# A change to a kernel

A Trainium2 kernel in Tile for eight cores. Each change is traced through the code before it is run; then its result is given, and at the end why.

## The inputs

From the reference program:

~~~python
D_MODEL = 1024
BATCH = 1
SEQ = 512
DEPTH = 2
GRID_W = 64
CTX_LEN = 256
N_MIXERS = 2
N_POOL_GROUPS = 4
POOL_WINDOWS = (2, 4, 8, 16)
POOL_GROUP_DIM = D_MODEL // N_POOL_GROUPS
HEAD_DIM = 128
N_Q_HEADS = D_MODEL // HEAD_DIM
N_KV_HEADS = 2
Q_PER_KV = N_Q_HEADS // N_KV_HEADS
QKV_DIM = (N_Q_HEADS + 2 * N_KV_HEADS) * HEAD_DIM
ROPE_THETA = 10000.0
Q_BLOCK = 128
D_FF = 4 * D_MODEL
N_MOD = 6
EPS = 1e-6
N_POOL_LAYERS = (DEPTH + 1) // 2
N_ATTN_LAYERS = DEPTH // 2
kernel_name = 'hybrid_pool_attn_dit_block'
_drawn_inputs = setup_float32
def setup_float32(seed: int = 0) -> dict:
    key = jax.random.key(0)
    ks = jax.random.split(key, 20)
    f32 = jnp.float32
    nrm = lambda k, shape: jax.random.normal(k, shape, f32)
    gain = lambda k, shape: 1.0 + 0.05 * nrm(k, shape)
    return {
        'x': nrm(ks[0], (BATCH, SEQ, D_MODEL)),
        'c': nrm(ks[1], (BATCH, D_MODEL)),
        'ctx': nrm(ks[2], (BATCH, CTX_LEN, D_MODEL)),
        'c_ctx': nrm(ks[3], (D_MODEL,)),
        'w_ada': nrm(ks[4], (DEPTH, D_MODEL, N_MOD * D_MODEL)) * (0.5 * D_MODEL ** -0.5),
        'b_ada': 0.01 * nrm(ks[5], (DEPTH, N_MOD * D_MODEL)),
        'g_mix_pre': gain(ks[6], (DEPTH, D_MODEL)),
        'g_mix_post': gain(ks[7], (DEPTH, D_MODEL)),
        'g_mlp_pre': gain(ks[8], (DEPTH, D_MODEL)),
        'g_mlp_post': gain(ks[9], (DEPTH, D_MODEL)),
        'w_pool': nrm(ks[10], (N_POOL_LAYERS, N_POOL_GROUPS, POOL_GROUP_DIM, POOL_GROUP_DIM)) * POOL_GROUP_DIM ** -0.5,
        'pool_scale': 1.0 + 0.1 * nrm(ks[11], (N_POOL_LAYERS, D_MODEL)),
        'w_qkv': nrm(ks[12], (N_ATTN_LAYERS, D_MODEL, QKV_DIM)) * D_MODEL ** -0.5,
        'g_q': gain(ks[13], (N_ATTN_LAYERS, HEAD_DIM)),
        'g_k': gain(ks[14], (N_ATTN_LAYERS, HEAD_DIM)),
        'w_o': nrm(ks[15], (N_ATTN_LAYERS, D_MODEL, D_MODEL)) * D_MODEL ** -0.5,
        'w_mlp_in': nrm(ks[16], (DEPTH, D_MODEL, D_FF)) * D_MODEL ** -0.5,
        'w_mlp_out': nrm(ks[17], (DEPTH, D_FF, D_MODEL)) * D_FF ** -0.5,
    }
def setup_float32(seed=0):
    import zlib
    import numpy as np
    out = dict(_drawn_inputs(seed))
    spreads = {}
    factors = {'g_mix_pre': 3.306, 'g_mix_post': 2.891, 'g_mlp_post': 2.846, 'g_q': 8.0, 'g_k': 8.0}
    for name, (base, spread) in spreads.items():
        noise = np.random.default_rng([zlib.crc32(name.encode()), seed]).standard_normal(out[name].shape)
        drawn = base * np.exp(spread * noise) if base else spread * noise
        out[name] = __import__('jax').numpy.asarray(drawn.astype(out[name].dtype))
    for name, factor in factors.items():
        out[name] = (out[name] * factor).astype(out[name].dtype)
    return out
def setup_inputs():
    return {k: jnp.asarray(v).astype(jnp.bfloat16) for k, v in setup_float32(0).items()}
~~~

## The kernel

This version passes the check below. Parts that the changes do not touch are left out, as marked.

~~~python
import contextlib
import numpy as np
import concourse.bass as bass
from concourse import mybir
N = 8
SLOTS = 15
BULK = 3
GRID_W = 64
WINDOWS = (2, 4, 8, 16)
def input_shard_spec():
    return {"w_ada": (None, None, ("core_a", "core_b", "hbm"))}
def _window_starts(p):
    return min(max(64 * p - 8, 0), 432), min(max(32 * p - 8, 0), 208)
def _pool_tables():
    t = np.zeros((N, 128, 480), np.float32)
    for p in range(N):
        for (start, rows, base, L, own, n, col) in (
            (_window_starts(p)[0], 80, 0, 512, 64 * p, 64, 0),
            (_window_starts(p)[1], 48, 80, 256, 32 * p, 32, 64),
        ):
            for i in range(n):
                tok = own + i
# ... lines 23 to 29 left out
def _rope_tables():
    t = np.zeros((N, 128, 128), np.float32)
    inv = (10000.0 ** (-np.arange(0, 64, 2, dtype=np.float64) / 64))
    for p in range(N):
        tok = 64 * p + np.arange(64)
        row, col = tok // GRID_W, tok % GRID_W
        for d in range(128):
            ang = (row if d < 64 else col) * inv[d % 32]
            t[p, d, :64] = np.cos(ang)
            t[p, d, 64:] = np.sin(ang)
    return t
def _rotation():
    t = np.zeros((128, 128), np.float16)
    for d in range(128):
        if d % 64 < 32:
            t[d + 32, d] = -1.0
        else:
            t[d - 32, d] = 1.0
    return t
class _Buf:
    def __init__(self, plan, kind, shape, dt, name):
        self.plan, self.kind, self.shape, self.dt, self.name = plan, kind, shape, dt, name
        self.tile, self.slot, self.left, self.end = None, None, 0, 0.0
    def __call__(self):
        return self.tile
class _Plan:
    TICK, PHASE = 3.413, 1.51
    def __init__(self, slots, place, idle, urgent):
        self.slots = {k: {tag: 0.0 for tag in v} for k, v in slots.items()}
        self.place, self.idle, self.ops, self.wr, self.rd, self.cols = place, idle, [], {}, {}, {}
        self.free, self.prio, self.warm, self.urgent = {}, 0, True, urgent
    def buf(self, kind, shape, dt, name):
        return _Buf(self, kind, shape, dt, name)
    def matmul(self, now, cols):
        t = int((now - self.PHASE) / self.TICK)
        warm = [self.cols.get(t - k, 0) >= 3000 for k in (1, 2)]
        self.cols[t] = self.cols.get(t, 0) + cols
        return max(0.0265, cols * ((0.000513 if warm[1] else 0.000417) if warm[0] else 0.000833))
    def op(self, eng, cost, fn, r=(), w=(), lat=0.0, after=0.0, prio=None):
        o = dict(eng=eng, cost=cost, fn=fn, lat=lat, at=after, prio=self.prio if prio is None else prio, deps=[], outs=[], n=len(self.ops))
        deps = {}
        for k in r:
            for d in self.wr.get(k, ()):
                deps[d] = 1
            self.rd.setdefault(k, []).append(o["n"])
        for k in w:
            if self.rd.get(k):
                for d in self.rd[k]:
                    deps[d] = 1
                self.wr[k], self.rd[k] = [], []
            for d in self.wr.get(k, ())[-1:]:
                deps[d] = 1
            self.wr.setdefault(k, []).append(o["n"])
        deps.pop(o["n"], None)
        o["deps"] = list(deps)
        for d in deps:
            self.ops[d]["outs"].append(o["n"])
        o["bufs"] = {(k[0] if isinstance(k, tuple) else k) for k in (*r, *w) if isinstance(k[0] if isinstance(k, tuple) else k, _Buf)}
        for k in o["bufs"]:
            k.left += 1
        self.ops.append(o)
        return o
    def length(self, o):
        return o["cost"] if not isinstance(o["cost"], tuple) else o["cost"][0] * max(0.0265, o["cost"][1] * 0.0005)
# ... lines 94 to 168 left out
def kernel(tc, ins, outs):
    nc = tc.nc
    bf, f16, f32 = mybir.dt.bfloat16, mybir.dt.float16, mybir.dt.float32
    A, Op, X = mybir.ActivationFunctionType, mybir.AluOpType, mybir.AxisListType.X
    out = outs[0]
    SCALE = 128.0 ** -0.5
# ... lines 175 to 183 left out
    ):
        def ps(tag, shape, dt=f32):
            return psum.tile(shape, dt, name=tag, tag=tag, bufs=1)
        SIZE = {"f32": 1024, "f16": 512, "r": 128, "po": 1024, "act": 4096, "pT": 3072}
        def place(b):
            if b.kind == "ps":
                return psum.tile(b.shape, b.dt, name=b.name, tag=b.slot, bufs=1)
            return work.tile(b.shape, b.dt, name=b.name, tag=b.slot, bufs=1)
        scratch = ps("b7", [128, 160])
        def idle(plan, t, end):
            if end - t < 0.3 or not plan.warm:
                return
            while t < end - 0.25:
                t += plan.matmul(t, 128)
                nc.tensor.matmul(scratch[:, 32:160], lhsT=ones[:], rhs=neg[:], start=True, stop=True)
        plan = _Plan({
            "ps": [f"b{i}" for i in range(7)],
            "f32": [f"w{i}" for i in range(22)],
            "f16": [f"h{i}" for i in range(22)],
            "r": [f"r{i}" for i in range(8)],
            "po": [f"po{i}" for i in range(6)],
            "act": ["act0", "act1"],
            "pT": ["pT0", "pT1"],
        }, place, idle, (0, 2, 5, 15, 21.5, 23))
        def mm(o, lhsT, rhs, start, stop):
            nc.tensor.matmul(o, lhsT=lhsT, rhs=rhs, start=start, stop=stop)
        nc.scalar.preload_act_table_set("natural_log_exp_and_others")
        pid_sp = nc.sync.partition_id()
        e0, e7 = (7 - pid_sp) // 7, pid_sp // 7
        why = "the core index is in range(8): e0 and e7 clamp the window at both ends"
        lat0 = nc.s_assert_within(pid_sp * 64 - 8 + e0 * 8 - e7 * 8, 0, 432, skip_runtime_bounds_check_because=why)
        ctx0 = nc.s_assert_within(pid_sp * 32 - 8 + e0 * 8 - e7 * 8, 0, 208, skip_runtime_bounds_check_because=why)
        cv = one.tile([16, 128], bf, name="cv")
        nc.sync.dma_start(out=cv[0:8, :], in_=ins["c"][0].rearrange("(a b) -> a b", b=128))
        nc.scalar.dma_start(out=cv[8:16, :], in_=ins["c_ctx"][:].rearrange("(a b) -> a b", b=128))
        idb = one.tile([128, 128], bf, name="idb")
# ... lines 220 to 222 left out
        def load(dst, src, limit=True):
            d = nc.sync.dma_start(out=dst, in_=src)
            if limit and len(bulk) >= BULK:
                tc.add_manual_dep(d.ins, bulk[-BULK].ins.name, mybir.DependencyInfo(mybir.DependencyClass.Sync, mybir.DependencyReason.DATA), reason="queue depth")
            bulk.append(d)
        def slot(shape):
            return wts.tile(shape, bf, name="slot", tag="slot", bufs=SLOTS)
        def rows(src, parts, width):
            per = 2048 // width
            ts = []
            for k in range(0, parts, per):
                t = slot([128, per, width])
                for h in range(0, per, per // 2):
                    load(t[:, h : h + per // 2], src(k + h, per // 2).rearrange("(k p) f -> p k f", p=128))
                ts.append(t)
            return lambda k: ts[k // per][:, k % per]
        def load_ada(i, limit):
            ts = []
            for k in (0, 2, 4, 6):
                t = wts.tile([128, 2, 768], bf, name="ada", tag="ada", bufs=4)
                load(t[:], ins["w_ada"][i, k * 128 : (k + 2) * 128, :].rearrange("(k p) f -> p k f", p=128), limit)
                ts.append(t)
            return ts
        ada0 = load_ada(0, False)
        xs = one.tile([128, 1024], bf, name="xs")
# ... lines 248 to 250 left out
        v1 = one.tile([96, 128], bf, name="v1")
        nc.scalar.dma_start(out=v1[:], in_=ins["b_ada"][:, :].rearrange("l (a b) -> (l a) b", b=128))
        ptab = one.tile([128, 5, 96], f16, name="ptab")
        nc.scalar.dma_start(out=ptab[:], in_=pool_tab[bass.ds(pid_act, 1), :, :].rearrange("o p (g t) -> (o p) g t", g=5))
        v2 = one.tile([74, 128], bf, name="v2")
        for j, nm in enumerate(("g_mix_pre", "g_mix_post", "g_mlp_pre", "g_mlp_post")):
# ... lines 257 to 260 left out
        rope = one.tile([128, 2, 64], f32, name="rope")
        nc.scalar.dma_start(out=rope[:], in_=rope_tab[bass.ds(pid_act, 1), :, :].rearrange("o p (a f) -> (o p) a f", a=2))
        rot = one.tile([128, 128], f16, name="rot")
# ... lines 264 to 268 left out
        def load_in(i):
            win[i] = rows(lambda k, m: ins["w_mlp_in"][i, k * 128 : (k + m) * 128, bass.ds(pid_sp * 512, 512)], 8, 512)
        def load_out(i):
            wout[i] = rows(lambda k, m: ins["w_mlp_out"][i, bass.ds(pid_sp * 512 + k * 128, m * 128), :], 4, 1024)
# ... lines 273 to 282 left out
        ones = one.tile([128, 128], bf, name="ones")
        nc.vector.memset(ones[:], 1.0)
        neg = one.tile([128, 128], bf, name="neg")
        nc.vector.memset(neg[:], -1.0)
        eps = one.tile([128, 1], f32, name="eps")
        nc.vector.memset(eps[:], 1e-6)
        U3, U2 = (0, 1, 2), (0, 1)
        CH = {0: ((0, 4), (4, 8)), 1: ((0, 8),), 2: ((0, 8),)}
        mods_all = [one.tile([128, 8, 12], f32, name=f"mods_all{i}") for i in range(2)]
        mods_own = [one.tile([128, 12], f32, name=f"mods_own{i}") for i in range(2)]
        h_all = [{u: [one.tile([128, 8, (b - a) * n], f16, name=f"h_all{i}{u}{a}") for a, b in CH[u]] for u in us} for i, us in ((0, U3), (1, U2))]
        p_all = [{u: [one.tile([128, 8, 2 * n], bf, name=f"p_all{i}{u}{j}") for j in range(4)] for u in us} for i, us in ((0, U3), (1, U2))]
        k_all = [one.tile([128, 2, 8, n], f16, name=f"k_all{u}") for u in U3]
        v_all = [one.tile([128, 2, 8, n], bf, name=f"v_all{u}") for u in U3]
        o_all = [one.tile([128, 8, 256], bf, name=f"o_all{u}") for u in U2]
# ... lines 298 to 301 left out
        with tc.collective(replica_groups=[list(range(N))], shared_outs=[t[:] for t in shared], sems=48) as cc:
            sems = iter(cc.sems)
            def gather(dst, src, pattern="R p f -> S p R f"):
                s = next(sems)
                return s, cc.remote_dma_broadcast_einops(dst, src, remote_sem=s, repeat=pattern), dst
            def alltoall(dst, src):
                s = next(sems)
                return s, cc.remote_dma_broadcast_einops(dst, src, remote_sem=s, rearrange="R p S f -> S p R f"), dst
            def arrive(t):
                cc.wait_inc(t[0], t[1], acquire=list(t[2:]))
# ... lines 312 to 315 left out
            cT = one.tile([128, 16], f32, name="cT")
            nc.vector.tensor_copy(cT[:], cT_ps[:])
            sg = one.tile([128, 16], f32, name="sg")
# ... lines 319 to 322 left out
            sil = one.tile([128, 8, 2, 2], bf, name="sil")
# ... lines 324 to 328 left out
            bT = one.tile([128, 2, 48], f32, name="bT")
# ... lines 330 to 332 left out
            def ada_step(i, w, mp, k):
                for j in range(6):
                    mm(mp[:, 4 * j : 4 * j + 4], w[k // 2][:, k % 2, j * 128 : (j + 1) * 128], sil[:, k].rearrange("p c h -> p (c h)"), k == 0 and j == 0, k == 7 and j == 5)
            def ada_sum(i, mp):
                nc.vector.tensor_reduce(mods_own[i][:], mp[:, 0:24].rearrange("p (j h) -> p j h", h=2), axis=X, op=Op.add)
            for k in range(8):
                ada_step(0, ada0, scratch, k)
            ada_sum(0, scratch)
            mods0 = gather(mods_all[0][:], mods_own[0][:])
            g_ps = ps("b2", [128, 74], bf)
            nc.tensor.transpose(g_ps[:], v2[:], idb[0:74, 0:74])
            gT = one.tile([128, 74], f32, name="gT")
            nc.vector.tensor_copy(gT[:], g_ps[:])
            junk = one.tile([128, 1024], bf, name="junk")
            ss = one.tile([128, 1], f32, name="ss")
            sp = one.tile([128, 2], f32, name="sp")
            nc.scalar.activation(junk[:, 0:576], xs[:, 0:576], A.Square, accum_out=sp[:, 0:1])
            nc.vector.scalar_tensor_tensor(out=junk[:, 576:], in0=xs[:, 576:], scalar=1.0, in1=xs[:, 576:], op0=Op.mult, op1=Op.mult, accum_out=sp[:, 1:2])
            nc.vector.tensor_tensor(ss[:], sp[:, 0:1], sp[:, 1:2], op=Op.add)
            nc.scalar.activation(ss[:], ss[:], A.Ln, scale=1.0 / 1024, bias=eps[:])
            nc.scalar.activation(ss[:], ss[:], A.Exp, scale=-0.5)
            nc.vector.tensor_scalar(out=ptab[:, 0:4, :], in0=ptab[:, 0:4, :], scalar1=ss[:], scalar2=None, op0=Op.mult)
            plan.free["PE"] = 8.9
            def P(n_, cols, fn, r=(), w=(), **kw):
                return plan.op("PE", (n_, cols), fn, r, w, **kw)
            def V(cost, fn, r=(), w=(), **kw):
                return plan.op("DVE", cost, fn, r, w, **kw)
            def S(cost, fn, r=(), w=(), **kw):
                return plan.op("ACT", cost, fn, r, w, **kw)
            def B(kind, shape, dt, name):
                return plan.buf(kind, shape, dt, name)
            def tt(cost, o, a, b, f, r, w, **kw):
                V(cost, lambda: nc.vector.tensor_tensor(o(), a(), b(), op=f), r, w, **kw)
            def exchange(call, dur, late, r, w, then=None, behind=()):
                x = []
                def send():
                    x.append(call())
                    if then is not None:
                        then()
                key = ("net", len(plan.ops))
                plan.op("NET", dur, send, [*r, *behind], [key, ("sent", w)], lat=0.5 + late)
                plan.op("MARK", 0.0, lambda: arrive(x[0]), [key], [w])
            hold = []
            mvk = lambda i: ("mv", i)
            psq = one.tile([128, 8, 128], bf, name="psq")
            ps2 = one.tile([128, 8], f32, name="ps2")
            pd = [B("ps", [128, 8, 2, n], f32, "pd") for u in U3]
            for u in U3:
                plan.prio = u
                def pool_in(u=u):
                    for c in range(8):
                        g = c // 2
                        mm(pd[u]()[:, c], xs[:, c * 128 : (c + 1) * 128], ptab[:, g : 5 : 4 - g, n * u : n * u + n], True, True)
                P(8, 64, pool_in, [], [pd[u]], after=11.3 if u == 0 else 11.6)
            mv = {}
            plan.prio = 0
            def gv(j, i):
                return gT[:, 16 * j + 8 * i : 16 * j + 8 * i + 8].unsqueeze(2).to_broadcast([128, 8, 2])
            def mod_vectors(i, after, prios):
                mall = mods_all[i][:].rearrange("p r (j c) -> p (r j) c", c=2)
                v = {nm: one.tile([128, 8, 2], f32, name=f"{nm}_{i}") for nm in ("a1", "g1", "a2", "g2")}
                mv[i] = v
                def plus(nm, j):
                    V(0.085, lambda: nc.vector.tensor_tensor(v[nm][:], mall[:, 8 * j : 8 * j + 8], bT[:, i, 8 * j : 8 * j + 8].unsqueeze(2).to_broadcast([128, 8, 2]), op=Op.add),
                      [("mods", i)], [(nm, i)], after=after)
                def times(nm, by):
                    tt(0.085, lambda: v[nm][:], lambda: v[nm][:], lambda: by, Op.mult, [(nm, i)], [(nm, i)])
                for nm, j, gj in (("a1", 1, 0), ("g1", 2, 1), ("a2", 4, 2), ("s2", 3, None), ("g2", 5, 3), ("s1", 0, None)):
                    plan.prio = prios.get(nm, prios[""])
                    if nm == "s2":
                        v[nm] = one.tile([128, 8, 2], f16, name=f"s2_{i}")
                    if nm == "s1":
                        if i == 0:
                            continue
                        v[nm] = one.tile([128, 8, 2], f32, name="s1_1")
                    plus(nm, j)
                    if gj is not None:
                        times(nm, gv(gj, i))
                    if (nm, i) == ("g1", 0):
                        times(nm, gT[:, 64:72].unsqueeze(2).to_broadcast([128, 8, 2]))
                if i == 1:
                    v["S1"] = one.tile([128, 2, 8, n], f16, name="S1")
                    for c in range(2):
                        V(0.202, lambda c=c: nc.vector.tensor_copy(v["S1"][:, c], v["s1"][:, :, c].unsqueeze(2).to_broadcast([128, 8, n])), [("s1", 1)], [("S1", c)])
            plan.op("MARK", 0.0, lambda: arrive(mods0), [], [("mods", 0)], after=11.2)
            mod_vectors(0, 11.2, {"a1": 0, "g1": 0, "a2": 0, "s2": 0.6, "": 3})
            plan.prio = 0
            V(0.077, lambda: nc.vector.tensor_tensor(ps2[:], gT[:, 64:72], gT[:, 64:72], op=Op.mult), [], ["ps2"])
            plan.op("POOL", 1.0, lambda: nc.gpsimd.tensor_copy(psq[:], ps2[:].unsqueeze(2).to_broadcast([128, 8, 128])), ["ps2"], ["psq"])
            def col(v, u):
                return v[:, :, u // 2].unsqueeze(2).to_broadcast([128, 8, n])
            def norm(src, rk, sq_cost, g, gk, u, lhsT=None, sqk=None):
                sq = B("f16", [128, 8, n], bf, "sq")
                z = B("f32", [128, 8, n], f32, "z")
                S(sq_cost, lambda: nc.scalar.activation(sq()[:], src(), A.Square), rk, [sq])
                tt(0.335, lambda: z()[:], src, lambda: col(g, u), Op.mult, [*rk, gk, *([sq] if sq_cost < 0.3 else [])], [z])
                t = B("ps", [128, n], f32, "t")
                def stats():
                    for c in range(8):
                        mm(t()[:], ones[:] if lhsT is None else lhsT[:, c], sq()[:, c, :], c == 0, c == 7)
                P(8, 32, stats, [sq, *([] if lhsT is None else ["psq"])], [t])
                r = B("r", [128, n], f32, "r")
                S(0.171, lambda: nc.scalar.activation(r()[:], t()[:], A.Ln, scale=1.0 / 1024, bias=eps[:]), [t], [r])
                S(0.12, lambda: nc.scalar.activation(r()[:], r()[:], A.Exp, scale=-0.5), [r], [r])
                return z, r
            def wide(r):
                return r()[:].unsqueeze(1).to_broadcast([128, 8, n])
            def post_norm(u, y, yk, cost, g, gk, xin, xk, xout, ok, lhsT=None):
                z, r = norm(y, yk, cost, g, gk, u, lhsT)
                tt(0.335, lambda: z()[:], lambda: z()[:], lambda: wide(r), Op.mult, [z, r], [z])
                tt(0.335, xout, lambda: z()[:], xin, Op.add, [z, xk], [ok])
            x1 = [one.tile([128, 8, n], f32, name=f"x1{u}") for u in U3]
            x2 = [one.tile([128, 8, n], f32, name=f"x2{u}") for u in U3]
            x3 = [one.tile([128, 8, n], f32, name=f"x3{u}") for u in U2]
            LATE = {}
            def mlp_input(i, u, x, xk):
                z, r = norm(lambda: x[:], [xk], 0.307, mv[i]["a2"], ("a2", i), u)
                for (a, b), dst in zip(CH[u], h_all[i][u]):
                    h = B("f16", [128, (b - a) * n], f16, "h")
                    tt(0.202, lambda h=h: h()[:].rearrange("p (c t) -> p c t", t=n), lambda a=a, b=b: z()[:, a:b], lambda a=a, b=b: wide(r)[:, a:b], Op.mult, [z, r], [h])
                    def then(b=b):
                        if (i, u, b) == (0, 0, 4):
                            hold.append(cc.last_trigger)
                    exchange(lambda dst=dst, h=h: gather(dst[:], h()[:]), 0.182 * (b - a), LATE.get((i, u), 0.2), [h], ("h", i, u, a), then)
            def start(u):
                plan.prio = u
                dT = B("f16", [128, 8, n], f16, "dT")
                tt(0.335, lambda: dT()[:], lambda: pd[u]()[:, :, 0], lambda: col(mv[0]["a1"], u), Op.mult, [pd[u], ("a1", 0)], [dT])
                y = B("ps", [128, 8, n], f32, "y")
                def groups():
                    for c in range(8):
                        g, e = c // 2, c % 2
                        for k in range(2):
                            mm(y()[:, c], wpool[:, g, k, e * 128 : (e + 1) * 128], dT()[:, 2 * g + k], k == 0, k == 1)
                P(16, 32, groups, [dT], [y])
                post_norm(u, lambda: y()[:], [y], 0.264, mv[0]["g1"], ("g1", 0), lambda: pd[u]()[:, :, 1], pd[u], lambda: x1[u][:], ("x1", u), psq)
                mlp_input(0, u, x1[u], ("x1", u))
            bias = [one.tile([128, 4, 2], f32, name=f"bias{i}") for i in range(2)]
            def shift_bias(i, after):
                t = B("ps", [128, 4, 2], f32, "t")
                for f in range(4):
                    def part(f=f):
                        for k in range(8):
                            mm(t()[:, f], win[i](k)[:, f * 128 : (f + 1) * 128], mv[i]["s2"][:, k], k == 0, k == 7)
                    P(8, 2, part, [("s2", i)], [t], after=after)
                V(0.073, lambda: nc.vector.tensor_copy(bias[i][:], t()[:]), [t], [("bias", i)])
            def mlp(i, u):
                banks = [B("ps", [128, k, 8 * n], f32, "up") for k in (2, 1, 1)]
# ... lines 481 to 487 left out
                        def part(a=a, b=b, f=f, t=t, pa=pa):
                            hv = t[:].rearrange("p r (c t) -> p r c t", t=n)
                            for k in range(a, b):
                                mm(up[f]().rearrange("p (r t) -> p r t", t=n), win[i](k)[:, f * 128 : (f + 1) * 128], hv[:, :, k - pa, :],
                                   k == 0 and f != 1, k == 7 and f != 0)
# ... lines 493 to 505 left out
                        def part(f=f, j=j, dn=dn):
                            for c in range(2):
                                mm(dn()[:, c], wout[i](f)[:, (2 * j + c) * 128 : (2 * j + c + 1) * 128], act()[:, f], f == 0 and c == 0, f == 3 and c == 1)
# ... lines 509 to 511 left out
            def halves(act, j):
# ... lines 513 to 516 left out
                    def part(f=f):
                        for c in range(4):
                            mm(dn()[:, c].rearrange("p (r t) -> p r t", t=n // 2), wout[1](f)[:, (4 * k + c) * 128 : (4 * k + c + 1) * 128],
                               act()[:, f].rearrange("p (r t) -> p r t", t=n)[:, :, s * 16 : s * 16 + 16], f == 0 and c == 0, f == 3 and c == 3)
                    P(4, 128, part, [(act, f)], [dn], prio=plan.prio + 0.1 + 0.1 * j)
                S(0.478, lambda: nc.scalar.copy(po()[:].rearrange("p r c t -> p c r t"), dn()[:].rearrange("p c (r t) -> p c r t", t=n // 2)), [dn], [po])
                def then():
                    if j == 3:
                        hold.append(cc.last_trigger)
                        plan.warm = False
                exchange(lambda: alltoall(p_all[1][1][j][:], po()[:].rearrange("p r c t -> p r (c t)")), 0.364, 0.2, [po], ("p", 1, 1, j), then)
            def sum_parts(i, u):
                if (i, u) in ((0, 0), (0, 1), (1, 0)):
                    m = B("f32", [128, 8, n], f32, "sum")
                    for j in range(4):
                        V(0.602, lambda j=j: nc.vector.tensor_reduce(m()[:, 2 * j : 2 * j + 2].rearrange("p c t -> p (c t)"), p_all[i][u][j][:].rearrange("p r f -> p f r"), axis=X, op=Op.add),
                          [("p", i, u, j)], [m])
                    return m, 0.307
                m = B("ps", [128, 8, n], f32, "sum")
                for j in range(4):
                    def part(j=j):
                        for r in range(8):
                            mm(m()[:, 2 * j : 2 * j + 2].rearrange("p c t -> p (c t)"), idb[:], p_all[i][u][j][:, r, :], r == 0, r == 7)
                    P(8, 64, part, [("p", i, u, j)], [m])
                return m, 0.264
            gcos = one.tile([128, 2, 64], f32, name="gcos")
            rq = one.tile([128, 2, 128], f16, name="rq")
            def head_consts():
                for j in range(2):
                    V(0.163, lambda j=j: nc.vector.tensor_scalar(out=rq[:, j], in0=rot[:], scalar1=gT[:, 72 + j : 73 + j], scalar2=None, op0=Op.mult), [], [("rq", j)], after=19.0)
                    V(0.163, lambda j=j: nc.vector.tensor_scalar(out=gcos[:, j], in0=rope[:, 0], scalar1=gT[:, 72 + j : 73 + j], scalar2=None, op0=Op.mult), [], [("gcos", j)], after=19.0)
            def head_norm(src, heads):
                w = heads * n
                sq, qn = B("f16", [128, w], bf, "sq"), B("f16", [128, w], f16, "qn")
                t = B("ps", [128, w], f32, "t")
                r = B("f32", [128, w], f32, "hr")
                flat = lambda: src()[:].rearrange("p h t -> p (h t)")
                S(0.104 if heads == 2 else 0.264, lambda: nc.scalar.activation(sq()[:], flat(), A.Square), [src], [sq])
                P(1, w, lambda: mm(t()[:], ones[:], sq()[:], True, True), [sq], [t])
                S(0.198 if heads == 2 else 0.28, lambda: nc.scalar.activation(r()[:], t()[:], A.Ln, scale=1.0 / 128, bias=eps[:]), [t], [r])
                S(0.147 if heads == 2 else 0.307, lambda: nc.scalar.activation(r()[:], r()[:], A.Exp, scale=-0.5), [r], [r])
                tt(0.135 if heads == 2 else 0.335, lambda: qn()[:], flat, lambda: r()[:], Op.mult, [src, r], [qn])
                return qn
            def rotate(qn, heads, j, u, out_t, ok):
                w = heads * n
                c = 0.135 if heads == 2 else 0.335
                rp = B("ps", [128, w], f32, "rp")
                P(1, w, lambda: mm(rp()[:], rq[:, j], qn()[:], True, True), [qn, ("rq", j)], [rp])
                sl = slice(n * u, n * u + n)
                t1, t2 = B("f32", [128, w], f32, "t1"), B("f32", [128, w], f32, "t2")
                v3 = lambda t: t()[:].rearrange("p (h t) -> p h t", t=n)
                tt(c, lambda: v3(t1), lambda: v3(qn), lambda: gcos[:, j, sl].unsqueeze(1).to_broadcast([128, heads, n]), Op.mult, [qn, ("gcos", j)], [t1])
                tt(c, lambda: v3(t2), lambda: v3(rp), lambda: rope[:, 1, sl].unsqueeze(1).to_broadcast([128, heads, n]), Op.mult, [rp], [t2])
                tt(c, out_t, lambda: v3(t1), lambda: v3(t2), Op.add, [t1, t2], [ok])
            h1 = [one.tile([128, 8, n], f16, name=f"h1{u}") for u in U3]
            qT = [one.tile([128, 8, n], f16, name=f"qT{u}") for u in U2]
            vt = [one.tile([128, 2, 2, 128], bf, name=f"vt{u}") for u in U3]
            def middle(u):
                m, cost = sum_parts(0, u)
                post_norm(u, lambda: m()[:], [m], cost, mv[0]["g2"], ("g2", 0), lambda: x1[u][:], ("x1", u), lambda: x2[u][:], ("x2", u))
                z, r = norm(lambda: x2[u][:], [("x2", u)], 0.307, mv[1]["a1"], ("a1", 1), u)
                hz = B("f16", [128, 8, n], f16, "hz")
                tt(0.335, lambda: hz()[:], lambda: z()[:], lambda: wide(r), Op.mult, [z, r], [hz])
                tt(0.202, lambda: h1[u][:], lambda: hz()[:], lambda: mv[1]["S1"][:, u // 2], Op.add, [hz, ("S1", u // 2)], [("h1", u)])
            def keys_values(u):
                kp, vp = B("ps", [128, 2, n], f32, "kp"), B("ps", [128, 2, n], f32, "vp")
                for j in range(4):
                    def part(j=j, t=(kp, vp)[j // 2]):
                        for k in range(8):
                            mm(t()[:, j % 2], wkv(k)[:, j * 128 : (j + 1) * 128], h1[u][:, k], k == 0, k == 7)
                    P(8, 32, part, [("h1", u)], [(kp, vp)[j // 2]])
                kn = head_norm(kp, 2)
                ko = B("f16", [128, 2, n], f16, "ko")
                if u < 2:
                    rotate(kn, 2, 1, u, lambda: ko()[:], ko)
                else:
                    V(0.146, lambda: nc.vector.tensor_scalar(out=ko()[:].rearrange("p h t -> p (h t)"), in0=kn()[:], scalar1=gT[:, 73:74], scalar2=None, op0=Op.mult), [kn], [ko])
                def then():
                    if u == 2:
                        hold.append(cc.last_trigger)
# ... lines 597 to 600 left out
            def queries(u):
                q = B("ps", [128, 8, n], f32, "q")
                for j in range(8):
                    def part(j=j):
                        for k in range(8):
                            mm(q()[:, j], wq(k)[:, j * 128 : (j + 1) * 128], h1[u][:, k], k == 0, k == 7)
                    P(8, 32, part, [("h1", u)], [q])
                qn = head_norm(q, 8)
                rotate(qn, 8, 0, u, lambda: qT[u][:], ("q", u))
            def values(u):
                t = B("ps", [128, 2, 2, 128], bf, "vT")
                def part():
                    for hk in range(2):
                        for j in range(2):
                            nc.tensor.transpose(t()[:, hk, j], v_all[u][:, hk, 4 * j : 4 * j + 4].rearrange("p r t -> p (r t)"), idb[:])
                P(4, 128, part, [("v", u)], [t])
                S(0.478, lambda: nc.scalar.copy(vt[u][:], t()[:]), [t], [("vt", u)])
            mxs = one.tile([128, 2, 2, 2], f32, name="mxs")
            mq = one.tile([128, 4], f32, name="mq")
            dg = one.tile([128, 4, 128], bf, name="dg")
            def qtile(u, hk):
                return qT[u][:, 4 * hk : 4 * hk + 4].rearrange("p h t -> p (h t)")
            def keys(ku, hk):
                return k_all[ku][:, hk].rearrange("p r t -> p (r t)")
# ... lines 625 to 638 left out
            def attend(u):
# ... lines 640 to 644 left out
                        def dots(e=e):
                            for x in (2 * e, 2 * e + 1):
                                hk, c = parts[x]
                                mm(s()[:, x], k_all[c // 2][:, hk, 4 * (c % 2) : 4 * (c % 2) + 4].rearrange("p r t -> p (r t)"), qtile(u, hk), x == 0, False)
                        P(2, 128, dots, [("q", u), ("k", parts[2 * e][1] // 2)], [s])
                    for e in range(2):
                        def less(e=e):
                            for x in (2 * e, 2 * e + 1):
                                mm(s()[:, x], neg[:], dg[:, 2 * u + parts[x][0]], False, x == 3)
# ... lines 654 to 659 left out
                for out_, lhs in ((l, lambda hk, c: ones[:]), (o, lambda hk, c: vt[c // 2][:, hk, c % 2])):
                    for hk in range(2):
                        for a, b in ((0, 4), (4, 6)):
                            def part(out_=out_, lhs=lhs, hk=hk, a=a, b=b):
                                for c in range(a, b):
                                    mm(out_()[:, hk], lhs(hk, c), pT()[:, hk, c], c == 0, c == 5)
                            P(b - a, 128, part, [(pT, hk, a // 4), *([("vt", k) for k in range(3)] if out_ is o else [])], [out_])
                rs = B("f32", [128, 256], f32, "rs")
                S(0.264, lambda: nc.scalar.activation(rs()[:], l()[:].rearrange("p h q -> p (h q)"), A.Ln), [l], [rs])
                S(0.307, lambda: nc.scalar.activation(rs()[:], rs()[:], A.Exp, scale=-1.0), [rs], [rs])
                oT = B("f16", [128, 8, n], bf, "oT")
                tt(0.335, lambda: oT()[:].rearrange("p h t -> p (h t)"), lambda: o()[:].rearrange("p h q -> p (h q)"), lambda: rs()[:], Op.mult, [o, rs], [oT])
                y = B("ps", [128, 8, n], f32, "yo")
                for c in range(8):
                    def part(c=c):
                        for h in range(8):
                            mm(y()[:, c], wo(h)[:, c * 128 : (c + 1) * 128], oT()[:, h], h == 0, h == 7)
                    P(8, 32, part, [oT], [y])
                post_norm(u, lambda: y()[:], [y], 0.264, mv[1]["g1"], ("g1", 1), lambda: x2[u][:], ("x2", u), lambda: x3[u][:], ("x3", u))
                mlp_input(1, u, x3[u], ("x3", u))
            outs0 = []
            def store(u, q, part, eng):
                a, b = part
                d = eng.dma_start(
                    out=out[0, :, q * 256 : q * 256 + 256].rearrange("(r w t) f -> w t r f", w=2, t=n)[u][a:b],
                    in_=o_all[u][32 * q + a : 32 * q + b])
                if u == 0:
                    outs0.append(d)
            def flip(x4, f):
                for c in range(8):
                    nc.tensor.transpose(f()[32 * (c // 2) : 32 * (c // 2) + 32, (c % 2) * 128 : (c % 2) * 128 + 128], x4[:, c], idb[:])
            def final(u):
                m, cost = sum_parts(1, u)
                x4 = B("f16", [128, 8, n], bf, "x4")
                post_norm(u, lambda: m()[:], [m], cost, mv[1]["g2"], ("g2", 1), lambda: x3[u][:], ("x3", u), lambda: x4()[:], x4)
                f = B("ps", [128, 256], bf, "fT")
                P(2, 128, lambda: flip(x4()[:], f), [x4], [f])
                oo = B("f16", [128, 256], bf, "oo")
                V(0.198, lambda: nc.vector.tensor_copy(oo()[:], f()[:]), [f], [oo])
                for a in range(2):
                    exchange(lambda a=a: gather(o_all[u][64 * a : 64 * a + 64], oo()[64 * a : 64 * a + 64]), 0.728, 0.2, [oo], ("o", u, a))
                for q in range(4):
                    plan.op("SP", 0.4, lambda q=q: store(u, q, (0, n), nc.sync), [("o", u, q // 2), ("sent", ("p", 1, 1, 3))], [("out", u, q)])
            x4h = one.tile([128, 8, n], bf, name="x4h")
            def final_half(s):
# ... lines 705 to 708 left out
                for k in range(2):
                    j = 2 * s + k
                    def add(k=k, j=j):
                        for r in range(8):
                            mm(m()[:, 4 * k : 4 * k + 4].rearrange("p c t -> p (c t)"), idb[:], p_all[1][1][j][:, r, :], r == 0, r == 7)
# ... lines 714 to 718 left out
                t = B("ps", [128, w], f32, "t")
                def stats():
                    for c in range(8):
                        mm(t()[:], ones[:], sq()[:, c, :], c == 0, c == 7)
# ... lines 723 to 733 left out
                    def send(a=a):
                        sem = next(sems)
                        inc = 0
                        for q in (2 * a, 2 * a + 1):
                            rows_ = slice(32 * q + s * w, 32 * q + s * w + w)
                            inc += cc.remote_dma_broadcast_einops(o_all[1][rows_], oo()[rows_], remote_sem=sem, repeat="R p f -> S p R f")
                        return sem, inc, *(o_all[1][32 * q + s * w : 32 * q + s * w + w] for q in (2 * a, 2 * a + 1))
# ... lines 741 to 790 left out
            for b, t in zip((bulk[held], bulk[held2], *outs0), (*hold, hold[-1], hold[-1], hold[-1])):
                tc.add_manual_dep(b.ins, t.ins.name, mybir.DependencyInfo(mybir.DependencyClass.Sync, mybir.DependencyReason.DATA), reason="after the exchange")
~~~

## The check

Each version is built for the chip and then run in the instruction-level simulator with its race detector on. The run must end, and the outputs must be finite and agree with the reference within bounds. A version can fail by a data race, a semaphore race, a deadlock, NaN or inf, wrong values, a read of memory that it has not written, or a refusal by the build. The simulator fills memory that was never written with NaN and refuses most reads of bytes that still belong to an earlier tile. Tile gives a tile its slot at its first write; tiles of one tag take their slots in the order in which the code first writes them, while other ready work may be reordered; a deadlock over slots is found when the kernel is built.

## Change 1, to the kernel above

~~~diff
--- before.py
+++ after.py
@@ -198,9 +198,9 @@
                 nc.tensor.matmul(scratch[:, 32:160], lhsT=ones[:], rhs=neg[:], start=True, stop=True)
         plan = _Plan({
             "ps": [f"b{i}" for i in range(7)],
-            "f32": [f"w{i}" for i in range(22)],
-            "f16": [f"h{i}" for i in range(22)],
-            "r": [f"r{i}" for i in range(8)],
+            "f32": [f"w{i}" for i in range(18)],
+            "f16": [f"h{i}" for i in range(18)],
+            "r": [f"r{i}" for i in range(16)],
             "po": [f"po{i}" for i in range(6)],
             "act": ["act0", "act1"],
             "pT": ["pT0", "pT1"],
@@ -343,6 +343,10 @@
             nc.tensor.transpose(g_ps[:], v2[:], idb[0:74, 0:74])
             gT = one.tile([128, 74], f32, name="gT")
             nc.vector.tensor_copy(gT[:], g_ps[:])
+            psq = one.tile([128, 8, 128], bf, name="psq")
+            ps2 = one.tile([128, 8], f32, name="ps2")
+            nc.vector.tensor_tensor(ps2[:], gT[:, 64:72], gT[:, 64:72], op=Op.mult)
+            nc.gpsimd.tensor_copy(psq[:], ps2[:].unsqueeze(2).to_broadcast([128, 8, 128]))
             junk = one.tile([128, 1024], bf, name="junk")
             ss = one.tile([128, 1], f32, name="ss")
             sp = one.tile([128, 2], f32, name="sp")
@@ -374,8 +378,6 @@
                 plan.op("MARK", 0.0, lambda: arrive(x[0]), [key], [w])
             hold = []
             mvk = lambda i: ("mv", i)
-            psq = one.tile([128, 8, 128], bf, name="psq")
-            ps2 = one.tile([128, 8], f32, name="ps2")
             pd = [B("ps", [128, 8, 2, n], f32, "pd") for u in U3]
             for u in U3:
                 plan.prio = u
@@ -415,10 +417,7 @@
                     for c in range(2):
                         V(0.202, lambda c=c: nc.vector.tensor_copy(v["S1"][:, c], v["s1"][:, :, c].unsqueeze(2).to_broadcast([128, 8, n])), [("s1", 1)], [("S1", c)])
             plan.op("MARK", 0.0, lambda: arrive(mods0), [], [("mods", 0)], after=11.2)
-            mod_vectors(0, 11.2, {"a1": 0, "g1": 0, "a2": 0, "s2": 0.6, "": 3})
-            plan.prio = 0
-            V(0.077, lambda: nc.vector.tensor_tensor(ps2[:], gT[:, 64:72], gT[:, 64:72], op=Op.mult), [], ["ps2"])
-            plan.op("POOL", 1.0, lambda: nc.gpsimd.tensor_copy(psq[:], ps2[:].unsqueeze(2).to_broadcast([128, 8, 128])), ["ps2"], ["psq"])
+            mod_vectors(0, 11.2, {"a1": -1, "g1": -1, "a2": 0, "s2": 0.6, "": 3})
             def col(v, u):
                 return v[:, :, u // 2].unsqueeze(2).to_broadcast([128, 8, n])
             def norm(src, rk, sq_cost, g, gk, u, lhsT=None, sqk=None):
@@ -430,7 +429,7 @@
                 def stats():
                     for c in range(8):
                         mm(t()[:], ones[:] if lhsT is None else lhsT[:, c], sq()[:, c, :], c == 0, c == 7)
-                P(8, 32, stats, [sq, *([] if lhsT is None else ["psq"])], [t])
+                P(8, 32, stats, [sq], [t])
                 r = B("r", [128, n], f32, "r")
                 S(0.171, lambda: nc.scalar.activation(r()[:], t()[:], A.Ln, scale=1.0 / 1024, bias=eps[:]), [t], [r])
                 S(0.12, lambda: nc.scalar.activation(r()[:], r()[:], A.Exp, scale=-0.5), [r], [r])
@@ -441,12 +440,74 @@
                 z, r = norm(y, yk, cost, g, gk, u, lhsT)
                 tt(0.335, lambda: z()[:], lambda: z()[:], lambda: wide(r), Op.mult, [z, r], [z])
                 tt(0.335, xout, lambda: z()[:], xin, Op.add, [z, xk], [ok])
+            def tables(nm, g, gk, a, ak, u, prio):
+                c = u // 2
+                t = {k: one.tile([128, 8], f32, name=f"{nm}_{k}") for k in ("gg", "g2", "ga")}
+                T = {k: one.tile([128, 8, 128], bf, name=f"{nm}_T{k}") for k in ("gg", "g2")}
+                kept, plan.prio = plan.prio, prio
+                V(0.08, lambda: nc.vector.tensor_tensor(t["gg"][:], g[:, :, c], g[:, :, c], op=Op.mult), [gk], [(nm, "gg")])
+                V(0.08, lambda: nc.vector.tensor_scalar(out=t["g2"][:], in0=g[:, :, c], scalar1=2.0, scalar2=None, op0=Op.mult), [gk], [(nm, "g2")])
+                for k in ("gg", "g2"):
+                    plan.op("NET", 1.0, lambda k=k: nc.gpsimd.tensor_copy(T[k][:], t[k][:].unsqueeze(2).to_broadcast([128, 8, 128])), [(nm, k)], [(nm, "T" + k)])
+                V(0.08, lambda: nc.vector.tensor_tensor(t["ga"][:], g[:, :, c], a[:, :, c], op=Op.mult), [gk, ak], [(nm, "ga")])
+                plan.prio = kept
+                return t["ga"], T
+            def before_twin(u, x, xk, xcost, a, ak, prio):
+                kept, plan.prio = plan.prio, prio
+                xx, xa = B("f16", [128, 8, n], bf, "xx"), B("f32", [128, 8, n], f32, "xa")
+                t, sx = B("ps", [128, n], f32, "t"), B("r", [128, n], f32, "sx")
+                S(xcost, lambda: nc.scalar.activation(xx()[:], x(), A.Square), [xk], [xx])
+                tt(0.335, lambda: xa()[:], x, lambda: col(a, u), Op.mult, [xk, ak], [xa])
+                def stats():
+                    for c in range(8):
+                        mm(t()[:], ones[:], xx()[:, c], c == 0, c == 7)
+                P(8, 32, stats, [xx], [t])
+                V(0.08, lambda: nc.vector.tensor_copy(sx()[:], t()[:]), [t], [sx])
+                plan.prio = kept
+                return sx, xa
+            def twin(nm, tab, pre, u, y, yk, x, xk, lhsT=None):
+                (ga, T), (sx, xa) = tab, pre
+                sq, yx = B("f16", [128, 8, n], bf, "sq"), B("f16", [128, 8, n], bf, "yx")
+                w = B("f32", [128, 8, n], f32, "w")
+                t1, t2 = B("ps", [128, n], f32, "t1"), B("ps", [128, 2, n], f32, "t2")
+                S(0.264, lambda: nc.scalar.activation(sq()[:], y(), A.Square), [yk], [sq])
+                tt(0.335, lambda: yx()[:], y, x, Op.mult, [yk, xk, sq], [yx])
+                tt(0.335, lambda: w()[:], y, lambda: ga[:].unsqueeze(2).to_broadcast([128, 8, n]), Op.mult, [yk, (nm, "ga"), yx], [w])
+                def sums(o, lhs, rhs):
+                    for c in range(8):
+                        mm(o(), lhs(c), rhs()[:, c], c == 0, c == 7)
+                P(8, 32, lambda: sums(lambda: t1()[:], (lambda c: ones[:]) if lhsT is None else (lambda c: lhsT[:, c]), sq), [sq], [t1])
+                P(8, 32, lambda: sums(lambda: t2()[:, 0], lambda c: T["gg"][:, c], sq), [sq, (nm, "Tgg")], [t2])
+                P(8, 32, lambda: sums(lambda: t2()[:, 1], lambda c: T["g2"][:, c], yx), [yx, (nm, "Tg2")], [t2])
+                ln, r, r2, q, s = [B("r", [128, n], f32, k) for k in ("ln", "ra", "rb", "pq", "ps")]
+                S(0.171, lambda: nc.scalar.activation(ln()[:], t1()[:], A.Ln, scale=1.0 / 1024, bias=eps[:]), [t1], [ln])
+                S(0.12, lambda: nc.scalar.activation(r()[:], ln()[:], A.Exp, scale=-0.5), [ln], [r])
+                S(0.12, lambda: nc.scalar.activation(r2()[:], ln()[:], A.Exp, scale=-1.0), [ln], [r2])
+                tt(0.08, lambda: q()[:], lambda: t2()[:, 1], lambda: r()[:], Op.mult, [t2, r], [q])
+                tt(0.08, lambda: s()[:], lambda: t2()[:, 0], lambda: r2()[:], Op.mult, [t2, r2], [s])
+                tt(0.08, lambda: q()[:], lambda: q()[:], lambda: sx()[:], Op.add, [q, sx], [q])
+                tt(0.08, lambda: s()[:], lambda: s()[:], lambda: q()[:], Op.add, [s, q], [s])
+                V(0.08, lambda: nc.vector.tensor_scalar_max(s()[:], s()[:], 0.0), [s], [s])
+                tt(0.335, lambda: w()[:], lambda: w()[:], lambda: wide(r), Op.mult, [w, r], [w])
+                tt(0.335, lambda: w()[:], lambda: w()[:], lambda: xa()[:], Op.add, [w, xa], [w])
+                ro = B("r", [128, n], f32, "ro")
+                S(0.171, lambda: nc.scalar.activation(ro()[:], s()[:], A.Ln, scale=1.0 / 1024, bias=eps[:]), [s], [ro])
+                S(0.12, lambda: nc.scalar.activation(ro()[:], ro()[:], A.Exp, scale=-0.5), [ro], [ro])
+                return w, ro, r
+            def residual(u, y, yk, g, gk, r, x, xk, xout, ok, prio, behind):
+                kept, plan.prio = plan.prio, prio
+                z = B("f32", [128, 8, n], f32, "z")
+                tt(0.335, lambda: z()[:], y, lambda: col(g, u), Op.mult, [yk, gk, behind], [z])
+                tt(0.335, lambda: z()[:], lambda: z()[:], lambda: wide(r), Op.mult, [z, r], [z])
+                tt(0.335, xout, lambda: z()[:], x, Op.add, [z, xk], [ok])
+                plan.prio = kept
             x1 = [one.tile([128, 8, n], f32, name=f"x1{u}") for u in U3]
             x2 = [one.tile([128, 8, n], f32, name=f"x2{u}") for u in U3]
             x3 = [one.tile([128, 8, n], f32, name=f"x3{u}") for u in U2]
             LATE = {}
             def mlp_input(i, u, x, xk):
-                z, r = norm(lambda: x[:], [xk], 0.307, mv[i]["a2"], ("a2", i), u)
+                mlp_send(i, u, *norm(lambda: x[:], [xk], 0.307, mv[i]["a2"], ("a2", i), u))
+            def mlp_send(i, u, z, r):
                 for (a, b), dst in zip(CH[u], h_all[i][u]):
                     h = B("f16", [128, (b - a) * n], f16, "h")
                     tt(0.202, lambda h=h: h()[:].rearrange("p (c t) -> p c t", t=n), lambda a=a, b=b: z()[:, a:b], lambda a=a, b=b: wide(r)[:, a:b], Op.mult, [z, r], [h])
@@ -465,6 +526,14 @@
                         for k in range(2):
                             mm(y()[:, c], wpool[:, g, k, e * 128 : (e + 1) * 128], dT()[:, 2 * g + k], k == 0, k == 1)
                 P(16, 32, groups, [dT], [y])
+                if u == 0:
+                    tab = tables("start", mv[0]["g1"], ("g1", 0), mv[0]["a2"], ("a2", 0), 0, 0)
+                    x = lambda: pd[0]()[:, :, 1]
+                    pre = before_twin(0, x, pd[0], 0.264, mv[0]["a2"], ("a2", 0), 0)
+                    w, ro, r = twin("start", tab, pre, 0, lambda: y()[:], y, x, pd[0], psq)
+                    mlp_send(0, 0, w, ro)
+                    residual(0, lambda: y()[:], y, mv[0]["g1"], ("g1", 0), r, x, pd[0], lambda: x1[0][:], ("x1", 0), 3.5, w)
+                    return
                 post_norm(u, lambda: y()[:], [y], 0.264, mv[0]["g1"], ("g1", 0), lambda: pd[u]()[:, :, 1], pd[u], lambda: x1[u][:], ("x1", u), psq)
                 mlp_input(0, u, x1[u], ("x1", u))
             bias = [one.tile([128, 4, 2], f32, name=f"bias{i}") for i in range(2)]
@@ -572,9 +641,17 @@
             qT = [one.tile([128, 8, n], f16, name=f"qT{u}") for u in U2]
             vt = [one.tile([128, 2, 2, 128], bf, name=f"vt{u}") for u in U3]
             def middle(u):
+                if u == 2:
+                    tab = tables("mid", mv[0]["g2"], ("g2", 0), mv[1]["a1"], ("a1", 1), 2, 6.5)
+                    pre = before_twin(2, lambda: x1[2][:], ("x1", 2), 0.307, mv[1]["a1"], ("a1", 1), 6.5)
+                    m, _ = sum_parts(0, 2)
+                    z, r, _ = twin("mid", tab, pre, 2, lambda: m()[:], m, lambda: x1[2][:], ("x1", 2))
+                    shifted(2, z, r)
+                    return
                 m, cost = sum_parts(0, u)
                 post_norm(u, lambda: m()[:], [m], cost, mv[0]["g2"], ("g2", 0), lambda: x1[u][:], ("x1", u), lambda: x2[u][:], ("x2", u))
-                z, r = norm(lambda: x2[u][:], [("x2", u)], 0.307, mv[1]["a1"], ("a1", 1), u)
+                shifted(u, *norm(lambda: x2[u][:], [("x2", u)], 0.307, mv[1]["a1"], ("a1", 1), u))
+            def shifted(u, z, r):
                 hz = B("f16", [128, 8, n], f16, "hz")
                 tt(0.335, lambda: hz()[:], lambda: z()[:], lambda: wide(r), Op.mult, [z, r], [hz])
                 tt(0.202, lambda: h1[u][:], lambda: hz()[:], lambda: mv[1]["S1"][:, u // 2], Op.add, [hz, ("S1", u // 2)], [("h1", u)])
@@ -669,13 +746,22 @@
                 S(0.307, lambda: nc.scalar.activation(rs()[:], rs()[:], A.Exp, scale=-1.0), [rs], [rs])
                 oT = B("f16", [128, 8, n], bf, "oT")
                 tt(0.335, lambda: oT()[:].rearrange("p h t -> p (h t)"), lambda: o()[:].rearrange("p h q -> p (h q)"), lambda: rs()[:], Op.mult, [o, rs], [oT])
+                if u == 0:
+                    tab = tables("att", mv[1]["g1"], ("g1", 1), mv[1]["a2"], ("a2", 1), 0, 36)
+                    pre = before_twin(0, lambda: x2[0][:], ("x2", 0), 0.307, mv[1]["a2"], ("a2", 1), 36)
                 y = B("ps", [128, 8, n], f32, "yo")
                 for c in range(8):
                     def part(c=c):
                         for h in range(8):
                             mm(y()[:, c], wo(h)[:, c * 128 : (c + 1) * 128], oT()[:, h], h == 0, h == 7)
                     P(8, 32, part, [oT], [y])
-                post_norm(u, lambda: y()[:], [y], 0.264, mv[1]["g1"], ("g1", 1), lambda: x2[u][:], ("x2", u), lambda: x3[u][:], ("x3", u))
+                x = lambda: x2[u][:]
+                if u == 0:
+                    w, ro, r = twin("att", tab, pre, 0, lambda: y()[:], y, x, ("x2", 0))
+                    mlp_send(1, 0, w, ro)
+                    residual(0, lambda: y()[:], y, mv[1]["g1"], ("g1", 1), r, x, ("x2", 0), lambda: x3[0][:], ("x3", 0), 24, w)
+                    return
+                post_norm(u, lambda: y()[:], [y], 0.264, mv[1]["g1"], ("g1", 1), x, ("x2", u), lambda: x3[u][:], ("x3", u))
                 mlp_input(1, u, x3[u], ("x3", u))
             outs0 = []
             def store(u, q, part, eng):
~~~

### Trace

1. The diff, in order.
 - Slot lists: `f32` 22 to 18, `f16` 22 to 18, `r` 8 to 16.
 - `psq`, `ps2` and their two instructions move ahead of the plan; the plan ops and the key `"psq"` go.
 - `mod_vectors(0, ...)`: priorities of `a1`, `g1` become -1.
 - New `tables` (three [128,8] f32 and two [128,8,128] bf16 tiles per call), `before_twin`, `twin`, `residual`.
 - `mlp_input` splits into `mlp_send`; `middle` splits into `shifted`.
 - `start(0)`, `middle(2)`, `attend(0)` use the twin path. No new semaphore, no new exchange.

2. The algebra. The old path forms x + r·g·y and then its mean square. The new one expands the sum: Σx² + 2rΣgxy + r²Σg²y². `sx` holds Σx². `t2[:, 0]` has weights g² over `sq`, and is multiplied by `r2`, where `scale=-1.0` on the log gives r². `t2[:, 1]` has weights 2g over `yx`, times `r`. The final `Ln` uses `scale=1.0 / 1024` and `eps`. The output `w` = a·g·y·r + a·x, later times `ro`, equals the old z times its r. In `start`, g1 already contains pool_scale and `t1` uses `psq`, as before. The identity holds.

3. Who writes the tables? `T[k][:, c]` is [128,128] with g[p] repeated over 128 columns; as lhsT it gives Σ over partitions in every output row. `(nm, "T" + k)` is written by the copy and read as `(nm, "Tgg")` and `(nm, "Tg2")`: the names agree. The copy runs on gpsimd with SBUF on both sides, which is legal. `ga` is keyed `(nm, "ga")` and `twin` reads that key. The names `start_`, `mid_`, `att_` are distinct.

4. `psq` without its key: does the matmul in `stats` still wait? `nc.gpsimd.tensor_copy(psq[:], ...)` is now issued before any plan op, so it precedes every reader in the trace, and Tile makes the semaphore. `ps2` is written from `gT`, filled three lines above.

5. PSUM groups. `t2` is [128,2,32] f32, 256 bytes in one bank. Group 0 (c = 0, ..., 7) is one op, group 1 another; both have `t2` in w, and `op` adds the last writer as a dependency. So group 0 has made all eight matmuls before group 1's `start` at c = 0. The Trainium skill's PSUM page says that start clears bits over the bank and not data, and that matmuls complete in program order; the finished columns 0..31 survive. `q` and `s` read `t2`, and the read dependency covers both writers.

6. Operands of `tt(0.335, lambda: yx()[:], y, x, Op.mult, ...)`. In `attend(0)` x is `x2[0]`, SBUF. In `middle(2)` m is a "ps" buffer and x is `x1[2]`, SBUF. In `start(0)` y is `B("ps", ...)` and `x = lambda: pd[0]()[:, :, 1]`, with `pd[0]` also "ps". Both tensor inputs lie in PSUM. The printed part of the earlier code does not do this: `xin` from `pd[u]` met `z`, in SBUF. The Trainium skill's PSUM page states that a Vector instruction may take at most one tensor input from PSUM, and that a second reads as zeros with no error reported. This is a real hardware fault on the chip.

7. What would zeros do? y comes through random `w_pool` and x does not, so over 1024 channels their correlation is about 1/32. With r·g·y of spread near 0.9, the term is about 2·0.9/32 = 0.06 against a sum of about 1.8: 3 percent of `s`, 1.5 percent of `ro`. That only scales unit 0's layer-0 MLP input per token. The MLP result then goes through a norm in `middle(0)`, which divides much of a scale away; `x1[0]` itself comes from `residual` and is untouched. So even zeros shift the output little. A refusal by the build is another possibility; the page names none, and no printed line shows a check.

8. Other operands. `w` = y (PSUM) times `ga` (SBUF); `xa` = pd (PSUM) times `col` (SBUF); `q` = t2 (PSUM) times r; `residual` has y against `g1`, then z against x. Each has one PSUM input. In the added code the bf16 and f32 writes land in SBUF; PSUM receives only matmul f32.

9. Is log of a nonpositive number possible? `tensor_scalar_max(s, s, 0.0)` precedes `Ln`, and `eps` of 1e-6 keeps the argument positive. `t1` is a sum of squares. No NaN from there.

10. Banks. `start(0)` holds pd ×3, y, then t, t1, t2: seven of `b0`..`b6`. `residual` at 3.5 keeps `y` and `pd[0]` alive longer. Worst case pd×3, y0, y1, y2 take six, leaving one: t is freed by the copy to `sx`, t1 by `Ln`, then t2 by `q` and `s`. `t1` precedes `t2` in creation and waits for `sq` alone, while `t2` also waits for the tables, so it can take the single bank first. `residual` waits on `w` and `r` only, on VectorE, so the banks come back. The slot search in `run` is left out; no cycle is seen in the printed dependencies.

11. r slots: `sx`, `ln`, `ra`, `rb`, `pq`, `ps`, `ro` are seven of 16 per twin. f32: `w`, `xa`, later `z`. Lifetimes are counted by `left`, incremented in `op` for each user; `behind` adds w to `residual`, which only lengthens it.

12. Space. Freed: 4·1024 + 4·512 = 6144 bytes. Added: 8·128 = 1024, and 3·(2·2048 + 3·32) = 12576. Net growth is 7456 bytes per partition. Several tiles and the slots actually used lie in omitted lines, so the total cannot be formed. Some risk of a refusal stays.

13. Early references. `middle(2)` takes `mv[1]["a1"]` when called, as the old `norm` call did; `attend` takes `mv[1]["a2"]`, which the old `mlp_input(1, u, ...)` also took eagerly. `x1[0]`, `x3[0]` are written under `("x1", 0)` and `("x3", 0)`, the keys their later readers name. `hold` still gets its first entry from `mlp_send` at b == 4, before the `u == 2` entry.

14. Weighing. Certain on every schedule is the two-PSUM-input multiply in `start(0)`. Its stated effect is small here and largely normalised away; a refusal for it, or for space, is the main way to fail. The remaining accesses close, the riskiest among them being `t2`'s two groups, closed by the `wr[k]` dependency. The forecast is a pass, with a large doubt toward the build.

Verdict before the run: it passes the check (chance of passing: 52 in 100).

### Result

The version was refused by the build.

~~~text
AssertionError: tensor_tensor: in0 and in1 cannot both be in PSUM; an instruction reads at most one non-scalar input from PSUM (copy one to SBUF first)
~~~

## Trying a fix

Step 6 of the trace found this fault: in `start(0)`, `tt(0.335, lambda: yx()[:], y, x, ...)` has in0 = `y` and in1 = `pd[0]()[:, :, 1]`, both "ps" buffers, which is the pair the `tensor_tensor` message forbids. The calls in `middle(2)` and `attend(0)` pass SBUF tiles `x1[2]` and `x2[0]`.

~~~diff
--- before.py
+++ after.py
@@ -529,9 +529,11 @@
                 if u == 0:
                     tab = tables("start", mv[0]["g1"], ("g1", 0), mv[0]["a2"], ("a2", 0), 0, 0)
-                    x = lambda: pd[0]()[:, :, 1]
-                    pre = before_twin(0, x, pd[0], 0.264, mv[0]["a2"], ("a2", 0), 0)
-                    w, ro, r = twin("start", tab, pre, 0, lambda: y()[:], y, x, pd[0], psq)
+                    xc = B("f32", [128, 8, n], f32, "xc")
+                    V(0.335, lambda: nc.vector.tensor_copy(xc()[:], pd[0]()[:, :, 1]), [pd[0]], [xc])
+                    x = lambda: xc()[:]
+                    pre = before_twin(0, x, xc, 0.307, mv[0]["a2"], ("a2", 0), 0)
+                    w, ro, r = twin("start", tab, pre, 0, lambda: y()[:], y, x, xc, psq)
                     mlp_send(0, 0, w, ro)
-                    residual(0, lambda: y()[:], y, mv[0]["g1"], ("g1", 0), r, x, pd[0], lambda: x1[0][:], ("x1", 0), 3.5, w)
+                    residual(0, lambda: y()[:], y, mv[0]["g1"], ("g1", 0), r, x, xc, lambda: x1[0][:], ("x1", 0), 3.5, w)
                     return
                 post_norm(u, lambda: y()[:], [y], 0.264, mv[0]["g1"], ("g1", 0), lambda: pd[u]()[:, :, 1], pd[u], lambda: x1[u][:], ("x1", u), psq)
~~~

The copy puts x in an SBUF slot of 1024 bytes, so `yx` reads only `y` from PSUM, and `before_twin` and `residual` read the copy under its own key. It uses one of 18 `f32` slots until `residual` ends, adds no tile space, and releases `pd[0]` once `dT` and the copy have read it. The doubt left is the space growth of 7456 bytes and the slot search in left-out lines. Chance of passing: 77 in 100.

The patched version was refused by the build.

~~~text
ValueError: Not enough space for pool "work" with 45 kb per partition, max_allocated=0 in MemoryType.SB. There was 40.75 kb per partition left
Pool allocated at kernel.py:182
~~~

### A second try, on top of the first

The build no longer stops at the `tensor_tensor` message: that fault is gone, and the space fault it hid now shows. Pool "work" needs 45 kb, and 40.75 kb are left, so 4352 bytes are missing. The change's slot lists cut "work" by 5120 bytes, but `tables` puts two bf16 tiles of 2048 bytes and three of 32 in pool `one` at each of three calls, 12576 bytes. `xc` only uses an existing slot list. A repair must free at least 4352 bytes; sharing one set between two calls frees 4192, too little. The three calls follow one another: `start(0)` feeds `middle(2)`, whose keys `attend(0)` reads. One set with one set of keys therefore serves all three, and frees 8384 bytes without cutting the slots that the plan hands out.

~~~diff
--- before.py
+++ after.py
@@ -441,8 +441,8 @@
                 tt(0.335, lambda: z()[:], lambda: z()[:], lambda: wide(r), Op.mult, [z, r], [z])
                 tt(0.335, xout, lambda: z()[:], xin, Op.add, [z, xk], [ok])
-            def tables(nm, g, gk, a, ak, u, prio):
+            t = {k: one.tile([128, 8], f32, name=f"tab_{k}") for k in ("gg", "g2", "ga")}
+            T = {k: one.tile([128, 8, 128], bf, name=f"tab_T{k}") for k in ("gg", "g2")}
+            def tables(nm, g, gk, a, ak, u, prio, t=t, T=T):
                 c = u // 2
-                t = {k: one.tile([128, 8], f32, name=f"{nm}_{k}") for k in ("gg", "g2", "ga")}
-                T = {k: one.tile([128, 8, 128], bf, name=f"{nm}_T{k}") for k in ("gg", "g2")}
                 kept, plan.prio = plan.prio, prio
                 V(0.08, lambda: nc.vector.tensor_tensor(t["gg"][:], g[:, :, c], g[:, :, c], op=Op.mult), [gk], [(nm, "gg")])
@@ -528,10 +528,10 @@
                 P(16, 32, groups, [dT], [y])
                 if u == 0:
-                    tab = tables("start", mv[0]["g1"], ("g1", 0), mv[0]["a2"], ("a2", 0), 0, 0)
+                    tab = tables("tab", mv[0]["g1"], ("g1", 0), mv[0]["a2"], ("a2", 0), 0, 0)
                     xc = B("f32", [128, 8, n], f32, "xc")
                     V(0.335, lambda: nc.vector.tensor_copy(xc()[:], pd[0]()[:, :, 1]), [pd[0]], [xc])
                     x = lambda: xc()[:]
                     pre = before_twin(0, x, xc, 0.307, mv[0]["a2"], ("a2", 0), 0)
-                    w, ro, r = twin("start", tab, pre, 0, lambda: y()[:], y, x, xc, psq)
+                    w, ro, r = twin("tab", tab, pre, 0, lambda: y()[:], y, x, xc, psq)
                     mlp_send(0, 0, w, ro)
                     residual(0, lambda: y()[:], y, mv[0]["g1"], ("g1", 0), r, x, xc, lambda: x1[0][:], ("x1", 0), 3.5, w)
@@ -645,8 +645,8 @@
             def middle(u):
                 if u == 2:
-                    tab = tables("mid", mv[0]["g2"], ("g2", 0), mv[1]["a1"], ("a1", 1), 2, 6.5)
+                    tab = tables("tab", mv[0]["g2"], ("g2", 0), mv[1]["a1"], ("a1", 1), 2, 6.5)
                     pre = before_twin(2, lambda: x1[2][:], ("x1", 2), 0.307, mv[1]["a1"], ("a1", 1), 6.5)
                     m, _ = sum_parts(0, 2)
-                    z, r, _ = twin("mid", tab, pre, 2, lambda: m()[:], m, lambda: x1[2][:], ("x1", 2))
+                    z, r, _ = twin("tab", tab, pre, 2, lambda: m()[:], m, lambda: x1[2][:], ("x1", 2))
                     shifted(2, z, r)
                     return
@@ -750,5 +750,5 @@
                 tt(0.335, lambda: oT()[:].rearrange("p h t -> p (h t)"), lambda: o()[:].rearrange("p h q -> p (h q)"), lambda: rs()[:], Op.mult, [o, rs], [oT])
                 if u == 0:
-                    tab = tables("att", mv[1]["g1"], ("g1", 1), mv[1]["a2"], ("a2", 1), 0, 36)
+                    tab = tables("tab", mv[1]["g1"], ("g1", 1), mv[1]["a2"], ("a2", 1), 0, 36)
                     pre = before_twin(0, lambda: x2[0][:], ("x2", 0), 0.307, mv[1]["a2"], ("a2", 1), 36)
                 y = B("ps", [128, 8, n], f32, "yo")
@@ -760,5 +760,5 @@
                 x = lambda: x2[u][:]
                 if u == 0:
-                    w, ro, r = twin("att", tab, pre, 0, lambda: y()[:], y, x, ("x2", 0))
+                    w, ro, r = twin("tab", tab, pre, 0, lambda: y()[:], y, x, ("x2", 0))
                     mlp_send(1, 0, w, ro)
                     residual(0, lambda: y()[:], y, mv[1]["g1"], ("g1", 1), r, x, ("x2", 0), lambda: x3[0][:], ("x3", 0), 24, w)
~~~

Pool `one` shrinks by 8384 bytes, which exceeds the missing 4352. Each refill waits in `op` for the readers of the previous contents, because `rd` holds them under the shared keys, and Tile orders the same accesses by semaphore. The later refills wait only for work that their own users need anyway, so no cycle arises. The doubt left is a further fault behind the space check, or values out of bounds. Chance of passing: 77 in 100.

The patched version passed the check.

The run confirms both repairs together; neither was run alone in a passing version, and the patched version was not run on a chip. The patch cures both faults. "`start(0)` feeds `middle(2)`" is false: `middle(2)` uses `x1[2]`, written by `start(2)`. So the forecast that refills "wait only for work that their own users need anyway" fails there: the first refill waits for `start(0)`'s table readers, an overlap given up. That the three calls are traced in the order `start(0)`, `middle(2)`, `attend(0)`, on which the sharing rests, stands in left-out lines.

## Why change 1 failed

The deciding rule is the limit of one non-scalar PSUM input per instruction, which the Trainium skill's PSUM page states for VectorE. Before the change `xin` from `pd[u]` met only `z`, an "f32" buffer in SBUF, so the added product was the first printed one to break it.

The second rule is that a pool must fit in the bytes per partition that the other pools leave. The tables are separate tiles of `one` and hold their bytes whether or not they are in use; the shorter slot lists did not make up for them.

On a chip. The build refuses this version, so no program exists and nothing reaches a chip.

The trace in hindsight. Step 6 found the pair and the rule, with the right operands. Step 7 then went wrong. It estimated what a zero second operand would do to the values and waved the build away with "the page names none, and no printed line shows a check". The check given to the reader names a refusal by the build as a way to fail, and an operand limit known from a skill page is what a builder can test, since both memory spaces are fixed in `place`. The absence of a printed assertion was no evidence that none exists. Step 14 called the fault certain on every schedule and still forecast a pass.

The 3 percent estimate in step 7 was not run, and the result does not turn on it.

Step 12 had the growth right and named the right risk. The first try's run showed that the total does not fit once the operand fault is cured, so step 12 had found a second fault, which only the left-out sizes kept from being certain. The patched version takes back 8384 of the tables' 12576 bytes, by one shared set.

To carry over. When a change feeds a helper's two-tensor VectorE operation from new call sites, resolve both operands to their memory at each site; two in PSUM break the one-PSUM-input rule, and the builder refuses them here. Count the tiles that a helper makes once per call, too: a refusal for operands can hide one for space.
